# A change to a kernel

A Trainium2 kernel in raw Bass. Each change is traced through the code before it is run; then its result is given, and at the end why.

## The inputs

From the reference program:

~~~python
D_MODEL = 1024
BATCH = 1
SEQ = 512
DEPTH = 2
HEAD_DIM = 64
N_Q_HEADS = 8
N_KV_HEADS = 2
GQA_GROUP = N_Q_HEADS // N_KV_HEADS
WINDOW = 128
ROPE_THETA = 10000.0
RET_HEADS = 4
RET_QK_DIM = 128
RET_V_DIM = 2 * RET_QK_DIM
RET_CHUNK = 128
RET_THETA = 10000.0
D_FF = 4 * D_MODEL
EPS = 1e-6
ATT_Q = N_Q_HEADS * HEAD_DIM
ATT_KV = N_KV_HEADS * HEAD_DIM
RET_QK = RET_HEADS * RET_QK_DIM
RET_V = RET_HEADS * RET_V_DIM
SPLIT_SIZES = (ATT_Q, ATT_KV, ATT_KV, RET_QK, RET_QK, RET_V, RET_V, D_MODEL, D_MODEL)
W_IN = sum(SPLIT_SIZES)
SPLIT_POINTS = tuple(int(v) for v in np.cumsum(SPLIT_SIZES)[:-1])
CHUNK = 64
Q_BLOCK = 128
ATT_HEADS = 8
ATT_HEAD_DIM = 64
IDX_HEADS = 8
IDX_DIM = 64
TOPK_MAX = 256
ROPE_THETA_2 = 500000.0
ROPE_FRACTION_DIV = 4
GLA_HEADS = 4
GLA_DK = 128
GLA_DV = 256
GLA_GATE_RANK = 16
GLA_TAU = 16.0
D_FF_2 = 2816
CONV_WIDTH = 3
LN_EPS = 1e-5
DN_ALPHA = (2.0 * DEPTH) ** 0.25
DN_BETA = (8.0 * DEPTH) ** -0.25
IDXQ_WIDTH = IDX_HEADS * IDX_DIM
def setup_inputs(seed=0):
    out = dict(first_inputs(seed))
    for name, value in second_inputs(seed + 1).items():
        if name != "x":
            out[name + "_2"] = value
    return out
def setup_inputs(seed=0):
    import zlib
    import numpy as np
    out = dict(_drawn_inputs(seed))
    spreads = {}
    factors = {'sinks': 6.766,
     'gla_b_gate_2': 4.4,
     'gla_norm_g_2': 8.0,
     'b_mix_out_2': 2.699,
     'conv_b_2': 6.002}
    for name, (base, spread) in spreads.items():
        noise = np.random.default_rng([zlib.crc32(name.encode()), seed]).standard_normal(out[name].shape)
        drawn = base * np.exp(spread * noise) if base else spread * noise
        out[name] = __import__('jax').numpy.asarray(drawn.astype(out[name].dtype))
    for name, factor in factors.items():
        out[name] = (out[name] * factor).astype(out[name].dtype)
    return out
~~~

## The kernel

This version passes the check below. Parts that the changes do not touch are left out, as marked.

~~~python
from contextlib import ExitStack
import numpy as np
import concourse.bass as bass
from concourse import mybir
F32 = mybir.dt.float32
F32R = mybir.dt.float32r
I32 = mybir.dt.int32
ALU = mybir.AluOpType
ACT = mybir.ActivationFunctionType
AX = mybir.AxisListType.X
P = 128
D = 1024
S = 512
DEPTH = 2
KD = D // P
NB = S // P
# ... lines 17 to 27 left out
GLA_HEADS, GLA_DK, GLA_DV, GLA_RANK, GLA_TAU = 4, 128, 256, 16, 16.0
# ... lines 29 to 41 left out
def _stream(i):
# ... lines 43 to 61 left out
    for l in range(DEPTH):
        w = i["w_in_2"][l]
        aq, ak, av, iq, ik, iw, gq, gk, gv, glr, gr, ga, gb = np.split(
# ... lines 65 to 70 left out
        gvp, grp = _cols(gv), _cols(gr)
        out += [gvp[0]]
        for h in range(GLA_HEADS - 1):
            out += [gvp[h + 1], grp[h]]
        out += [grp[GLA_HEADS - 1]]
# ... lines 76 to 106 left out
CA = dict(ident=0, ones=128, decay=512, xi=1024, zeta=1536, mask=1540)
CB = dict(ident=0, ones=128, later=384, total=512, inv=514)
CW = 1796
# ... lines 110 to 151 left out
    def after(self, *names, own=True):
        need = {}
        for name in names:
            if name is None or (name not in self.marks and not self.marks.get("complete")):
                continue
            who, n = self.marks[name]
            need[who] = max(need.get(who, 0), n)
        if own:
            need[self.name] = self.n
        for who, n in need.items():
            if n > 0:
                self.eng.wait_ge(self.sems[who], n)
    def done(self, instruction, *name):
        instruction.then_inc(self.sem, 1)
        self.n += 1
        if name:
            self.marks[name if len(name) > 1 else name[0]] = (self.name, self.n)
def program(nc, stream, x_in, consts_in, rot_in, vec_in, wgate_in, pos_in, out, marks):
    ctx = ExitStack()
    with ctx:
# ... lines 172 to 189 left out
        CT = sb("ct", [P, CW])
        ROT = sb("rotary", [P, 2, S])
        VEC = sb("vec", [P, 2, VW])
        ST = sb("stats", [P, 108])
        WG = sb("w_gate", [32, S])
        PS = ctx.enter_context(nc.psum_tensor("ps", [P, 8, S], F32))
# ... lines 196 to 221 left out
        def at_b(l):
            n = DEPTH * NPA + NPB * l
            return dict(iq=n, misc=n + 2, q=n + 3, k=n + 5, v=n + 7, ga=n + 9, gq=n + 13, gk=n + 15, wa=n + 16,
                        gv=n + 19, gb=n + 27, wb=n + 31, wo=n + 35, ff=n + 39)
# ... lines 226 to 231 left out
        def _(sp):
# ... lines 233 to 247 left out
        def _(pool):
# ... lines 249 to 279 left out
        def pairs_a(l):
            out = []
            for i in range(16):
                n, j = i // 4, i % 4
                k0, nk = max(n - 1, 0), min(n + 1, 2)
                out.append(dict(nk=nk * P, q=AR[:, j, n * P:(n + 1) * P], k=AR[:, 4, k0 * P:(k0 + nk) * P],
                                v=lambda kb, k0=k0: AR[:, 5, (k0 + kb) * P:(k0 + kb + 1) * P],
                                mask=CT[:, 1796 - nk * P:1796], sink=2 * j,
# ... lines 288 to 290 left out
        def pairs_b(l):
            out = []
            for i in range(16):
                b, j = i // 4, i % 4
                out.append(dict(nk=(b + 1) * P, q=AR[:, j, b * P:(b + 1) * P], k=AR[:, 4 + j, 0:(b + 1) * P],
                                v=lambda kb, j=j: AR[:, 14 + kb, 2 * j * 64:(2 * j + 2) * 64],
                                mask=mask_b(b), sink=None,
                                ready=[("b", l, "roped", 7)] + [("read", "b", l, "av", p, m) for p in range(2) for m in range(2)],
# ... lines 299 to 313 left out
        def run(work, n=1):
            for _ in range(n):
                next(work, None)
# ... lines 317 to 335 left out
        def _(pe):
# ... lines 337 to 350 left out
            def gemm_tiles(n, kt, ms, xh, xl, ready, name, halves=False):
                s = n % 2
                pe.wait_ge(lo_ready, n + 3)
                for m in range(ms):
# ... lines 355 to 365 left out
                    bank_reader[b] = ("read",) + name(m)
# ... lines 367 to 369 left out
            def gemm(*args):
                for _ in gemm_tiles(*args):
                    pass
            def gemm_first(n, kt, ms, xh, xl, ready, name):
# ... lines 374 to 378 left out
                for k in range(kt):
                    T.after(ready(k), own=False)
                    for m in range(ms):
# ... lines 382 to 384 left out
                        if k == kt - 1:
                            T.done(mm, *name(m))
                            bank_reader[banks[m]] = ("read",) + name(m)
                marks[("panel", n)] = marks[name(ms - 1)]
            def gemm_tok(*args):
                for _ in tok_tiles(*args):
                    pass
            def tok_tiles(n, ready, name, halves=False):
                s = n % 2
                pe.wait_ge(lo_ready, n + 3)
                for t in range(NB):
                    if t % 2 == 0:
                        b = next_bank(name(t // 2))
                        T.after(bank_reader[b], own=False)
                    for k in range(KD):
                        if t == 0:
                            T.after(ready(k), own=False)
                        ps = PS[:, b, (t % 2) * 256:(t % 2) * 256 + 256]
                        xh, xl = XH[:, k, t * P:(t + 1) * P], XL[:, k, t * P:(t + 1) * P]
                        wh, wl = WH[:, s, k * 256:(k + 1) * 256], WL[:, s, k * 256:(k + 1) * 256]
                        pe.matmul(ps, xh, wh, start=(k == 0), stop=False)
                        pe.matmul(ps, xl, wh, start=False, stop=False)
                        mm = pe.matmul(ps, xh, wl, start=False, stop=(k == KD - 1))
                    if t % 2:
                        T.done(mm, *name(t // 2))
                        bank_reader[b] = ("read",) + name(t // 2)
                        if t == NB - 1:
                            marks[("panel", n)] = marks[name(1)]
                    if t % 2 or halves:
                        yield
            def tok_pair(n, name, ready, t, l):
                for p in range(2):
                    yield from tok_tiles(n + p, ready, lambda m: (t, l, name, p, m))
            def column_sums(src, kt, bank, ready, after, name):
                T.after(*after, own=False)
                for k in range(kt):
                    T.after(ready(k), own=False)
                    mm = pe.matmul(PS[:, bank, :], CT[:, 128:256], src(k), start=(k == 0), stop=(k == kt - 1))
                    T.done(mm, *name, k)
                marks[name] = marks[name + (kt - 1,)]
            def token_sums(acc, bank, ready, name):
                T.after(ready, bank_reader[bank], own=False)
                for c in range(NB):
                    mm = pe.matmul(PS[:, bank, c:c + 1], acc[:, c * P:(c + 1) * P], CT[:, 128:129], start=True, stop=True)
                T.done(mm, *name)
            def keep_clock(bank, n):
                T.after(bank_reader[bank], own=False)
                for _ in range(2 * n):
                    pe.matmul(PS[:, bank, 0:2 * P], CT[:, 128:256], CT[:, 0:256], start=True, stop=True)
            def spread(bank, ready, name):
                T.after(ready, bank_reader[bank], own=False)
                for c in range(NB):
                    mm = pe.matmul(PS[:, bank, c * P:(c + 1) * P], ST[:, 104 + c:105 + c].broadcast_to([P, P]), CT[:, 0:128],
# ... lines 438 to 446 left out
            def attention(pairs, l, t, fillers):
# ... lines 448 to 455 left out
                def transposes(i):
                    nk = pairs[i]["nk"]
                    T.after((t, l, "p", i), *[(t, l, "pt_read", i - 1)] if i else bank_reader[6:8], own=False)
                    for v in range(2):
                        for c in range(0, nk, P):
                            mm = pe.transpose(PS[:, 6 + v, c:c + P], probs(i, nk)[:, v, c:c + P], CT[:, 0:128])
# ... lines 462 to 473 left out
                run(fillers, pieces(t)[0])
                scores(2)
                for i in range(16):
# ... lines 477 to 479 left out
                    run(fillers, pieces(t)[i + 1])
# ... lines 481 to 483 left out
                for _ in fillers:
                    pass
# ... lines 486 to 492 left out
            def mixer_gemms(l, w, t, gates):
                ring[0] = 4
                for _ in gates:
                    pass
# ... lines 497 to 501 left out
            def ffn(l, t, ff, groups, kt, base_t, base_d, base_h, h_ready, behind_panel=None, behind_tile=None):
# ... lines 503 to 505 left out
                def first_up():
# ... lines 507 to 511 left out
                    for k, j in steps:
                        if j == 0:
                            T.after(h_ready(k), own=False)
# ... lines 515 to 519 left out
                def up(g, s):
                    n = up_panel(ff, g, per)
                    slot = (up_panel(ff, s if isinstance(g, int) else s + 2, per)) % 2
                    for p in range(2):
                        pe.wait_ge(lo_ready, n + p + 3)
                        if isinstance(g, int) and g == 0 and p == 0:
                            if l or t == "b":
                                pe.wait_ge(up_read, base_t)
                            for k in range(KD):
                                T.after(h_ready(k), own=False)
# ... lines 530 to 593 left out
            for l in range(DEPTH):
# ... lines 595 to 598 left out
                h_ready = lambda k: (t, l, "h_lo", k)
                gemm_first(w["q"], KD, 2, XH, XL, h_ready, lambda m: (t, l, "q", m))
                gemm(w["kv"], KD, 2, XH, XL, h_ready, lambda m: (t, l, "q", 4 + m))
                T.after("consts_a", own=False)
                gemm(w["q"] + 2, KD, 2, XH, XL, h_ready, lambda m: (t, l, "q", 2 + m))
                T.after(("read", t, l, "q", 5), bank_reader[6], own=False)
                for n in range(NB):
                    mm = pe.transpose(PS[:, 6, n * P:(n + 1) * P], AR[:, 18, n * P:(n + 1) * P], CT[:, 0:128])
                T.done(mm, t, l, "v_tok")
                def retention_tiles(p, halves=False):
                    return gemm_tiles(w["rq"] + p, KD, 2, XH, XL, h_ready, lambda m: (t, l, "rqk", 2 * p + m), halves)
                for _ in retention_tiles(0):
                    pass
                bank_reader[6] = (t, l, "v_read")
                def fillers():
                    for p in range(1, 4):
                        yield from retention_tiles(p, True)
                    for p in range(4):
                        yield from gemm_tiles(w["ga"] + p, KD, 2, XH, XL, h_ready, lambda m: (t, l, "ga", 2 * p + m), True)
                    yield from tok_tiles(w["rv0"], h_ready, lambda m: (t, l, "rv", 0, m), True)
# ... lines 619 to 624 left out
                def fillers():
                    for h in range(RET_HEADS):
                        yield from gemm_tiles(w["rv"] + 2 * h + 1, KD, 2, XH, XL, h_ready, lambda m: (t, l, "rg", h, m))
                        if h + 1 < RET_HEADS:
                            yield from tok_tiles(w["rv"] + 2 * h + 2, h_ready, lambda m: (t, l, "rv", h + 1, m))
# ... lines 630 to 633 left out
                fill = fillers()
                for h in range(RET_HEADS):
                    q, k, v = AR[:, 6 + h, :], AR[:, 10 + h, :], values_a(h).rearrange("p a (b e) -> p (a b) e", b=2)
                    run(fill)
                    T.after((t, l, "r_out_read", h - 1) if h else (t, l, "s_read", 15), own=False)
                    for c in range(NB):
# ... lines 640 to 642 left out
                    for c in range(NB):
                        mm = pe.transpose(PS[:, 5, c * P:(c + 1) * P], k[:, c * P:(c + 1) * P], CT[:, 0:128])
# ... lines 645 to 647 left out
                    run(fill)
                    T.after((t, l, "kz", h), ("read", t, l, "rv", h, 0), ("read", t, l, "rv", h, 1),
                            (t, l, "state", h - 1, 3) if h else (t, l, "pt_read", 15), own=False)
                    for c in range(NB - 1):
# ... lines 652 to 654 left out
                    run(fill, 2 if h + 1 < RET_HEADS else 1)
                    T.after((t, l, "rs_decayed", h), (t, l, "qx", h), (t, l, "state", h, 3), own=False)
                    for e in range(2):
                        for c in range(NB):
# ... lines 659 to 666 left out
                run(fill)
# ... lines 668 to 680 left out
            for l in range(DEPTH):
                w, t = at_b(l), "b"
                T.after("consts_b", own=False)
                h_ready = lambda k: (t, l, "x_lo", k)
                for i in range(3):
                    (gemm if i else gemm_first)(w["iq"] + i, KD, 2, XH, XL, h_ready, lambda m: (t, l, "q", tiles_b(i)[m]))
                T.after(("read", t, l, "q", 13), bank_reader[6], own=False)
                for n in range(NB):
                    mm = pe.transpose(PS[:, 6, n * P:(n + 1) * P], AR[:, 18, n * P:(n + 1) * P], CT[:, 0:128])
# ... lines 690 to 699 left out
                for i in range(3, 7):
                    work = gemm_tiles(w["iq"] + i, KD, 2, XH, XL, h_ready, lambda m: (t, l, "q", tiles_b(i)[m]))
                    for j in tiles_b(i):
                        run(work)
                        for u in dots_behind(j):
                            dots(u)
                    run(work)
                bank_reader[4] = bank_reader[5] = (t, l, "dots_read", 10)
                bank_reader[6] = bank_reader[7] = (t, l, "dots_read", 11)
                for _ in tok_pair(w["v"], "av", h_ready, t, l):
                    pass
                for p in range(2):
                    gemm(w["ga"] + p, KD, 2, XH, XL, h_ready, lambda m: (t, l, "ga", 2 * p + m))
                def fillers():
                    for p in range(2, 4):
                        yield from gemm_tiles(w["ga"] + p, KD, 2, XH, XL, h_ready, lambda m: (t, l, "ga", 2 * p + m), True)
                    for p in range(2):
                        yield from gemm_tiles(w["gq"] + p, KD, 2, XH, XL, h_ready, lambda m: (t, l, "gq", 2 * p + m), True)
                    yield from tok_tiles(w["gk"], h_ready, lambda m: (t, l, "gk", 0, m), True)
                attention(pairs_b(l), l, t, fillers())
                T.after((t, l, "glr"), ("w_gate", l), own=False)
                for n in range(NB):
                    T.after((t, l, "s_read", 15) if n < 2 else (t, l, "pt_read", 15), own=False)
                    T.done(pe.matmul(PS[:, 4 + n, :], AR[0:32, 13, n * P:(n + 1) * P], WG[:, :],
                                     start=True, stop=True), t, l, "gate", n)
                for p in range(2):
                    (gemm if p else gemm_first)(w["wa"] + p, 4, 4, YH, YL, lambda k: (t, l, "ao_lo", k),
                                                lambda m: (t, l, "wa", 4 * p + m))
                gemm_tok(w["wa"] + 2, h_ready, lambda m: (t, l, "gk", 1, m))
# ... lines 729 to 745 stand in the diff
                    for h in range(GLA_HEADS):
                        if h + 1 < GLA_HEADS:
                            yield from tok_tiles(w["gv"] + 2 * h + 1, h_ready, lambda m: (t, l, "gv", h + 1, m))
                        yield from gemm_tiles(w["gv"] + min(2 * h + 2, 7), KD, 2, XH, XL, h_ready, lambda m: (t, l, "gr", h, m))
                    yield from gates
                def variance(h):
                    column_sums(lambda e: TMP[:, 0, :], 1, 3, lambda e: (t, l, "o_sq_sum", h),
                                [(t, l, "o_ms_read", h - 1) if h else bank_reader[3]], (t, l, "o_ms", h))
# ... lines 754 to 760 stand in the diff
                        if c % 2 == 0:
                            T.after((t, l, "state", h, c - 2) if c else ((t, l, "state", h - 1, 6) if h else bank_reader[2]),
                                    own=False)
                        T.done(pe.matmul(kv_bank(h, c),
                                         AR[hp:hp + 64, 4 + c // 2, h * P:(h + 1) * P],
                                         v[hp:hp + 64, c // 2, :], start=True, stop=True), t, l, "gkv", h, c)
                    kv(0)
                    kv(1)
                    for c in range(8):
                        T.after((t, l, "state", h, c), (t, l, "o_out_read", h - 1) if h and c == 0 else None, own=False)
                        for e in range(2):
                            mm = pe.matmul(PS[:, 6 + e, c * 64:(c + 1) * 64],
                                           AR[:, 12, (c % 2) * 256 + e * P:(c % 2) * 256 + (e + 1) * P],
                                           YSCR[:, KD + 4 + h, c * 64:(c + 1) * 64], start=True, stop=True)
                        T.done(mm, t, l, "g_out", h, c)
                        if c % 2 == 0 and c + 2 < 8:
                            kv(c + 2)
                            kv(c + 3)
                        if c % 2:
                            run(fill)
                        if c == 1 and h:
                            variance(h - 1)
                run(fill, 2)
                variance(GLA_HEADS - 1)
# ... lines 785 to 805 left out
        def _(act):
# ... lines 807 to 826 left out
            def read(name, dst, func=ACT.Copy, *after, **kw):
                A.after(name, *after)
                A.done(act.activation(dst, bank_of(*name), func, **kw), *(("read",) + name))
# ... lines 830 to 840 left out
            def root(sums, n, eps, name, after):
                A.after(*after)
                e = 96 if eps == EPS else 97
                A.done(act.activation(TMP[:, 3, :], sums, ACT.Sqrt, scale=1.0 / n, bias=ST[:, e:e + 1]), *name)
            def attention(pairs, l, t, fillers):
                def exponentials(i):
                    U, c, pr = pairs[i], 8 * (i % 2), probs(i, pairs[i]["nk"])
                    A.after((t, l, "negmax", i))
                    for v in range(2):
                        if v:
                            A.after()
                        A.done(act.activation(pr[:, v, :], pr[:, v, :], ACT.Exp, bias=ST[:, c + 2 + v:c + 3 + v],
                                              scale=-1.0, accum_out=ST[:, c + 4 + v:c + 5 + v]), t, l, "exp", i)
                    if U["sink"] is not None:
                        A.after()
                        A.done(act.activation(ST[:, c + 6:c + 8], ST[:, c + 6:c + 8], ACT.Exp), t, l, "exp", i)
# ... lines 857 to 865 left out
                run(fillers, tiles_in(t, -1))
                for i in range(17):
# ... lines 868 to 873 left out
                    if i < 16:
                        run(fillers, tiles_in(t, i))
# ... lines 876 to 878 left out
                for _ in fillers:
                    pass
            def gate_reads(l, w, t):
                for p in range(4):
                    hi(w["gb"] + p + 1)
                    for m in range(2):
                        j = 2 * p + m
                        free = (t, l, "r_gated", 3, 1) if j >= 6 else (t, l, "r_ms", 3) if j in (2, 3) else (t, l, "r_gated", 2, 1)
                        read((t, l, "gb", j), SB[:, j, :], ACT.Sigmoid, free if t == "a" else None)
                        yield
            def mixer_gemms(l, w, t, gates, squared=iter(())):
                rot = next_rot(l, t)
                if rot is not None:
                    run(gates, 1)
                    if t == "a":
                        const_dma(act, CT[:, 256:CW], consts_in[1, :, 256:CW], "consts_b")
                        run(gates, 2)
                    const_dma(act, AR[:, 12, :].bitcast(I32), pos_in, ("pos", rot))
                for _ in gates:
                    pass
# ... lines 899 to 913 left out
                for p in range(3):
                    hi(w["wo"] + p + 1)
                    if p:
                        run(squared, 2)
                hi_own(t, l, w["ff"])
                run(squared, 2)
# ... lines 920 to 1017 left out
            def warm_root():
                A.after("eps")
                A.done(act.activation(ST[:, 98:99], ST[:, 96:97], ACT.Sqrt))
            def token_root(bank, ready, name):
                A.after(ready)
                A.done(act.activation(ST[:, 100:104], PS[:, bank, 0:NB], ACT.Sqrt, scale=1.0 / D, bias=ST[:, 96:97]), *name)
            def norm(t, l, which, squared, bank, second_panel, to_x=False):
                for _ in squared:
                    pass
                if (t, l, which) == ("a", 0, "n1"):
                    const_dma(act, CT[:, 256:CW], consts_in[0, :, 256:CW], "consts_a")
# ... lines 1029 to 1037 left out
            const_dma(act, CT[:, 0:256], consts_in[0, :, 0:256], "ident_ones")
            const_dma(act, VEC[:, 0, :], vec_in[0], "vec0")
            for l in range(DEPTH):
# ... lines 1041 to 1048 left out
                for m in range(2):
                    read((t, l, "q", m), AR[:, m, :])
                hi(w["kv"] + 1)
                read((t, l, "q", 4), AR[:, 4, :])
                read((t, l, "q", 5), AR[:, 18, :])
                hi(w["q"] + 3)
                for m in range(2, 4):
                    read((t, l, "q", m), AR[:, m, :])
                A.after((t, l, "v_tok"))
                A.done(act.activation(AR[:, 5, :], PS[:, 6, :], ACT.Copy), t, l, "v_read")
                def retention_reads(p):
                    hi(w["rq"] + p + 1)
                    for m in range(2):
                        read((t, l, "rqk", 2 * p + m), AR[:, 6 + 2 * p + m, :])
                        yield
                def filler_reads():
                    for p in range(1, 4):
                        yield from retention_reads(p)
                    for p in range(4):
                        hi(w["ga"] + p + 1)
                        for m in range(2):
                            read((t, l, "ga", 2 * p + m), G[:, 2 * p + m, :], ACT.Sigmoid)
# ... lines 1071 to 1073 left out
                    for m in range(2):
                        read((t, l, "rv", 0, m), values_a(0)[:, m, :])
                        yield
                for _ in retention_reads(0):
                    pass
# ... lines 1079 to 1084 left out
                def rv_reads(h):
                    hi(w["rv"] + 2 * h + 1)
                    for m in range(2):
                        read((t, l, "rv", h, m), values_a(h)[:, m, :], ACT.Copy, (t, l, "ao_lo", 3),
# ... lines 1089 to 1091 left out
                def retention_fill_reads():
                    for h in range(RET_HEADS):
                        hi(w["rv"] + 2 * h + 2)
                        for m in range(2):
                            read((t, l, "rg", h, m), rg_unit(h, m), ACT.Silu,
                                 (t, l, "r_gated", h - 2, m) if h >= 2 else (t, l, "r_out", h - 1, 1) if h else None)
# ... lines 1098 to 1102 left out
                reads = retention_fill_reads()
                for h in range(RET_HEADS + 1):
                    run(reads)
                    if h < RET_HEADS:
                        A.after((t, l, "rkt", h), (t, l, "kv", h - 1) if h else (t, l, "pt", 15))
                        z = CA["zeta"] + h
                        A.done(act.activation(TMP[:, 1, :], PS[:, 5, :], ACT.Copy, scale=CT[:, z:z + 1]), t, l, "kz", h)
                    if h:
                        root(PS[:, 3, :], RET_V, EPS, (t, l, "r_ms_read", h - 1), [(t, l, "r_ms", h - 1), "eps"])
                    run(reads)
                    if h:
                        for e in range(2):
                            i = 2 * (h - 1) + e
                            split_hi(YH[:, i, :], AR[:, 18 + e, :], [(t, l, "r_gated", h - 1, e), (t, l, "wa", 7)],
                                     (t, l, "r_hi", i))
                    if h < RET_HEADS:
                        run(reads, 2 if h + 1 < RET_HEADS else 1)
# ... lines 1120 to 1126 left out
                squared = norm_squares(t, l, "n2", lambda k: ("read", t, l, "wo", k))
                mixer_gemms(l, w, t, gates, squared)
                def stream_hi(k):
                    A.after(("read", t, l, "wo", k), (t, l, "wo", 7))
                    g = VA["g_mlp"] + k
                    A.done(act.activation(XH[:, k, :], X[:, k, :], ACT.Copy, scale=VEC[:, l % 2, g:g + 1]), t, l, "h2_hi", k)
                run(squared)
# ... lines 1134 to 1138 left out
                for _ in squared:
                    pass
# ... lines 1141 to 1150 left out
            for l in range(DEPTH):
# ... lines 1152 to 1158 left out
                for i in range(7):
                    if i:
                        hi(w["iq"] + i + 1)
                    for j in tiles_b(i):
                        read((t, l, "q", j), AR[:, j if j < 13 else 18, :])
# ... lines 1164 to 1166 left out
                def tok_read(name, p, m):
                    u0 = (14 if name == "av" else 4) + 2 * m
                    A.after((t, l, name, p, m))
                    A.done(act.activation(AR[:, u0:u0 + 2, p * 256:(p + 1) * 256],
                                          bank_of(t, l, name, p, m).rearrange("p (a b) -> p a b", a=2), ACT.Copy),
                           "read", t, l, name, p, m)
# ... lines 1173 to 1176 left out
                def gate_a_reads(p):
                    hi(w["ga"] + p + 1)
                    for m in range(2):
                        read((t, l, "ga", 2 * p + m), G[:, 2 * p + m, :], ACT.Sigmoid)
                        yield
                for p in range(2):
                    for _ in gate_a_reads(p):
                        pass
                def filler_reads():
                    for p in range(2, 4):
                        yield from gate_a_reads(p)
                    for p in range(2):
                        hi(w["gq"] + p + 1)
                        for m in range(2):
                            read((t, l, "gq", 2 * p + m), YSCR[:, KD + 4 + 2 * p + m, :])
                            if (p, m) == (1, 1):
                                hi(w["wa"])
                            yield
                    for m in range(2):
                        tok_read("gk", 0, m)
                        yield
                attention(pairs_b(l), l, t, filler_reads())
                hi(w["wa"] + 1)
                for n in range(NB):
                    A.after((t, l, "gate", n))
                    A.done(act.activation(TMP[:, n, :], PS[:, 4 + n, :], ACT.Abs), t, l, "gate_abs", n)
                for n in range(NB):
                    A.after((t, l, "gate_abs", n), own=False)
                    A.done(act.activation(TMP[:, n, :], TMP[:, n, :], ACT.Exp, scale=-1.0), t, l, "gate_exp", n)
                for n in range(NB):
                    A.after((t, l, "gate_exp", n), own=False)
                    A.done(act.activation(TMP[:, n, :], TMP[:, n, :], ACT.Ln, bias=1.0), t, l, "soft", n)
                for p in range(1, 3):
                    hi(w["wa"] + p + 1)
                for m in range(2):
                    tok_read("gk", 1, m)
# ... lines 1213 to 1222 stand in the diff
                    for m in range(2):
                        A.after((t, l, "gv_mean", h, m), (t, l, "g_out", h - 2, 7) if h >= 2 else None)
                        for c in range(2):
                            e, mean = slice(256 * c, 256 * c + 256), 4 * (h % 2) + 2 * m + c
                            A.done(act.activation(AR[:, 14 + 2 * (h % 2) + m, e], bank_of(t, l, "gv", h, m)[:, e],
                                                  ACT.Identity, bias=ST[:, mean:mean + 1]), "read", t, l, "gv", h, m)
                        yield
                gates = gate_reads(l, w, t)
                def filler_reads():
                    for h in range(GLA_HEADS):
                        if h + 1 < GLA_HEADS:
                            yield from gv_reads(h + 1)
# ... lines 1235 to 1241 stand in the diff
                    for e in range(2):
                        A.after((t, l, "o_copied", h, e), (t, l, "kd", 3), (t, l, "o_ms", h - 1) if h else None)
                        A.done(act.activation(TMP[:, e, :], AR[:, 18 + e, :], ACT.Square), t, l, "o_sq", h, e)
                def gla_hi(h):
# ... lines 1246 to 1254 stand in the diff
                    run(reads)
                    if h:
                        root(PS[:, 3, :], GLA_DV, LN_EPS, (t, l, "o_ms_read", h - 1), [(t, l, "o_ms", h - 1), "eps"])
                    run(reads)
                    run(reads)
                    if h:
                        gla_hi(h - 1)
                    if h < GLA_HEADS:
                        for e in range(2):
                            A.after((t, l, "g_out", h, 7), (t, l, "r_lo", 2 * h - 1) if h else None)
                            A.done(act.activation(AR[:, 18 + e, :], PS[:, 6 + e, :], ACT.Copy, scale=GLA_DK ** -0.5),
                                   t, l, "o_copied", h, e)
                        marks[(t, l, "o_out_read", h)] = ("act", A.n)
                        run(reads)
                mixer_gemms(l, w, t, gates)
                for which, gain in (("ln1", VB["ln1_g"]), ("ln2", VB["ln2_g"])):
                    warm_root()
                    for _ in squares(lambda k: X[:, k, :], KD, lambda k: YSCR[:, k, :], lambda k: (t, l, which + "_centered", k),
                            lambda k: None, (t, l, which + "_sq")):
                        pass
                    A.after((t, l, which + "_token_ms"), "eps")
                    A.done(act.activation(ST[:, 100:104], ST[:, 100:104], ACT.Sqrt, scale=1.0 / D, bias=ST[:, 97:98]),
# ... lines 1277 to 1298 left out
        def _(dve):
            V = Steps(dve, "dve", sems["dve"], marks, sems)
            dve.sem_inc(down_added, CREDIT)
            V.done(dve.memset(ST[:, 96:97], EPS))
            V.done(dve.memset(ST[:, 97:98], LN_EPS), "eps")
# ... lines 1304 to 1306 left out
            def rope(x, swap, name, after, part=TMP[:, 2, :]):
                V.after(*after)
                V.done(dve.stream_shuffle(part, x, swap))
                V.after()
                V.done(dve.tensor_tensor(part, part, ROT[:, 1, :], ALU.mult))
# ... lines 1312 to 1314 left out
                V.done(dve.tensor_tensor(x, x, part, ALU.add), *name)
# ... lines 1316 to 1328 left out
            def token_inverse(t, l, which):
                V.after((t, l, which + "_root"))
                V.done(dve.reciprocal(ST[:, 104:108], ST[:, 100:104]), t, l, which + "_inverse")
# ... lines 1332 to 1350 left out
            def attention(pairs, l, t, steps):
                def maxima(i):
# ... lines 1353 to 1355 left out
                    for v in range(2):
                        least = ST[:, 16 + U["sink"] + v:17 + U["sink"] + v] if U["sink"] is not None else -TAKEN
                        V.done(dve.tensor_tensor_reduce(pr[:, v, :], U["mask"], PS[:, 4 + v, 0:nk], -(HD ** -0.5), least,
                                                        ALU.add, ALU.min, ST[:, c + 2 + v:c + 3 + v]), t, l, "s_read", i)
                    marks[(t, l, "negmax", i)] = ("dve", V.n)
                    if U["sink"] is not None:
                        V.after()
                        V.done(dve.tensor_tensor(ST[:, c + 6:c + 8], ST[:, c + 2:c + 4],
                                                 ST[:, 16 + U["sink"]:18 + U["sink"]], ALU.subtract), t, l, "negmax", i)
                def normalise(i):
# ... lines 1366 to 1368 left out
                    if U["sink"] is not None:
                        V.done(dve.tensor_tensor(ST[:, c + 4:c + 6], ST[:, c + 4:c + 6], ST[:, c + 6:c + 8], ALU.add))
                        V.after()
                    V.done(dve.reciprocal(ST[:, c:c + 2], ST[:, c + 4:c + 6]))
                    V.after()
                    V.done(dve.tensor_tensor(pr, pr, ST[:, c:c + 2].unsqueeze(2).broadcast_to([P, 2, nk]), ALU.mult),
# ... lines 1375 to 1377 left out
                for i in range(16):
                    run(steps, rounds(i) if t == "b" else min(i, 1))
# ... lines 1380 to 1385 left out
            def branch_gate(l, t):
                for m in range(8):
                    V.after((t, l, "wa", m), ("read", t, l, "ga", m))
                    V.done(dve.tensor_tensor(G[:, m, :], G[:, m, :], bank_of(t, l, "wa", m), ALU.mult),
                           "read", t, l, "wa", m)
            def angles(l):
# ... lines 1392 to 1395 left out
                V.done(dve.tensor_scalar(angle, angle, CT[:, 514:515], None, ALU.mult))
# ... lines 1397 to 1400 left out
                for part in (6.28125, 2 * np.pi - 6.28125):
                    V.after()
                    V.done(dve.scalar_tensor_tensor(angle, turns, -part, angle, ALU.mult, ALU.add))
                V.after()
                V.done(dve.tensor_scalar(angle, angle, -3.1415925, 3.1415925, ALU.max, ALU.min), "b", l, "angle")
            def rot_tables(l):
                V.after(("b", l, "sines"))
                V.done(dve.tensor_scalar(ROT[:, 1, :], ROT[:, 1, :], CT[:, 515:516], None, ALU.mult))
# ... lines 1409 to 1412 left out
            def mixer_gemms(l, t):
# ... lines 1414 to 1416 left out
                for m in range(8):
                    V.after((t, l, "wb", m), ("read", t, l, "gb", m))
                    V.done(dve.tensor_tensor(SB[:, m, :], SB[:, m, :], bank_of(t, l, "wb", m), ALU.mult),
                           "read", t, l, "wb", m)
# ... lines 1421 to 1427 left out
                for m in range(8):
                    V.after((t, l, "wo", m), (t, l, "x_scaled", m) if t == "b" else None)
                    V.done(dve.tensor_tensor(X[:, m, :], X[:, m, :], bank_of(t, l, "wo", m), ALU.add), "read", t, l, "wo", m)
                    if m >= 2 and (t == "b" or m < 7):
                        run(adding)
# ... lines 1433 to 1438 left out
                for _ in adding:
                    pass
            def ffn(l, t, groups, kt, base_t, base_d, base_h, adding):
# ... lines 1442 to 1489 left out
                def down(gc, gi, i):
                    g = gc + gi * i
                    for m in range(8):
# ... lines 1493 to 1495 left out
                        if gi == 0 and gc == groups - 1 and m >= 2:
                            if t == "b":
                                dve.wait_ge(down_added, CREDIT + base_d + 8 * g + m)
                            run(adding)
# ... lines 1500 to 1511 left out
                for _ in adding:
                    pass
            for l in range(DEPTH):
# ... lines 1515 to 1517 left out
                if l == 0:
                    run(square_sums(t, l, "n1"), KD)
# ... lines 1520 to 1523 left out
                V.done(dve.tensor_scalar(ST[:, 16:24], VEC[:, l % 2, o:o + 8], -1.0, None, ALU.mult))
                for j in (0, 1, 4, 2, 3):
                    rope(AR[:, j, :], SWAP_A, (t, l, "roped", j), [("read", t, l, "q", j), ("rot", l, 0)])
                def retention_ropes():
                    for j in range(8):
                        rope(AR[:, 6 + j, :], SWAP_R, (t, l, "roped", 5 + j), [("read", t, l, "rqk", j), ("rot", l, 1)],
# ... lines 1530 to 1533 left out
                def per_chunk(c0):
                    return CT[:, c0:c0 + P].unsqueeze(1).broadcast_to([P, NB, P])
                def chunks(ap):
                    return ap.rearrange("p (c i) -> p c i", c=NB)
                for h in range(RET_HEADS + 1):
# ... lines 1539 to 1541 left out
                    if h < RET_HEADS:
                        dec, xi = CA["decay"] + h * P, CA["xi"] + h * P
# ... lines 1544 to 1549 left out
                    if h:
                        inverse_root([(t, l, "r_ms_read", h - 1)])
                        for e in range(2):
                            V.after((t, l, "r_copied", h - 1, e))
                            V.done(dve.tensor_tensor(AR[:, 18 + e, :], AR[:, 18 + e, :], TMP[:, 3, :], ALU.mult))
                            V.after(("read", t, l, "rg", h - 1, e))
                            V.done(dve.tensor_tensor(AR[:, 18 + e, :], AR[:, 18 + e, :], rg_unit(h - 1, e), ALU.mult),
                                   t, l, "r_gated", h - 1, e)
# ... lines 1558 to 1575 left out
            for l in range(DEPTH):
                t = "b"
                V.after("vec2" if l == 0 else "vec3")
                def rope_b(j):
                    rope(AR[:, j, :], SWAP_B, (t, l, "roped", j), [("read", t, l, "q", j), (t, l, "rot_tables")],
# ... lines 1581 to 1583 left out
                iw = ST[:, 32:64].rearrange("p (n h) -> p n h", n=NB)
                V.after((t, l, "iw"))
                V.done(dve.tensor_scalar(iw, PS[:, 6, :].rearrange("p (n c) -> p n c", n=NB)[:, :, 32:40], 8 ** -0.5, None,
# ... lines 1587 to 1596 left out
                def weigh(i):
                    b = 1 + i // 4
                    sc = mask_b(b)
                    for u in (2 * i, 2 * i + 1):
# ... lines 1601 to 1603 left out
                        wcol = ST[:, 32 + 8 * b + h:33 + 8 * b + h]
# ... lines 1605 to 1615 left out
                def top_k():
                    for b in range(1, NB):
                        sc, other, best = mask_b(b), AR[:, 12, 0:(b + 1) * P], ST[:, 24:32]
                        for r in range(TOPK // 8):
                            src, dst = (sc, other) if r % 2 == 0 else (other, sc)
                            V.after((t, l, "dots", 11))
                            V.done(dve.max(best, src))
                            V.after()
                            V.done(dve.match_replace(dst, best, src, TAKEN))
                            if r == TOPK // 8 - 1:
                                V.after()
                                V.done(dve.tensor_scalar(sc, sc, TAKEN, NEG, ALU.not_equal, ALU.mult), t, l, "mask", b)
                            yield
                selection = top_k()
                run(selection, 2 * (TOPK // 8))
                attention(pairs_b(l), l, t, selection)
                for n in range(NB):
                    V.after((t, l, "soft", n), (t, l, "ao_hi", 3))
                    V.done(dve.scalar_tensor_tensor(AR[:, 8 + n, :], PS[:, 4 + n, :], 0.0, TMP[:, n, :],
                                                    ALU.min, ALU.subtract), t, l, "la", n)
                branch_gate(l, t)
                for n in range(NB):
                    V.after((t, l, "decay_read", n), *[("read", t, l, "gk", p, n // 2) for p in range(2)])
                    V.done(dve.tensor_tensor(AR[:, 4 + n, :], AR[:, 4 + n, :], TMP[:, n, :], ALU.mult), t, l, "kd", n)
# ... lines 1640 to 1646 stand in the diff
                    else:
                        V.done(dve.scalar_tensor_tensor(new, old, ST[:, 64 + 8 * h + c:65 + 8 * h + c], ps,
                                                        ALU.mult, ALU.add), t, l, "state", h, c)
                def value_mean(h, m):
                    mean = ST[:, 4 * (h % 2) + 2 * m:4 * (h % 2) + 2 * m + 2]
                    V.after((t, l, "gv", h, m), ("read", t, l, "gv", h - 2, m) if h >= 2 else None)
                    V.done(dve.tensor_reduce(mean, bank_of(t, l, "gv", h, m).rearrange("p (c e) -> p c e", c=2), AX, ALU.add))
                    V.after()
                    V.done(dve.tensor_scalar(mean, mean, -1.0 / GLA_DV, None, ALU.mult), t, l, "gv_mean", h, m)
                def gate(h):
                    for e in range(2):
                        g = VB["gla_g"] + 2 * h + e
                        V.after((t, l, "o_sq", h, e))
                        V.done(dve.scalar_tensor_tensor(AR[:, 18 + e, :], AR[:, 18 + e, :], VEC[:, l % 2, g:g + 1],
                                                        TMP[:, 3, :], ALU.mult, ALU.mult))
                        V.after(("read", t, l, "gr", h, e))
                        V.done(dve.tensor_tensor(AR[:, 18 + e, :], AR[:, 18 + e, :], AR[:, 8 + 2 * (h % 2) + e, :], ALU.mult),
# ... lines 1664 to 1669 stand in the diff
                            state(h, c)
                    if h:
                        V.after((t, l, "o_sq", h - 1, 0), (t, l, "o_sq", h - 1, 1))
                        V.done(dve.tensor_tensor(TMP[:, 0, :], TMP[:, 0, :], TMP[:, 1, :], ALU.add), t, l, "o_sq_sum", h - 1)
# ... lines 1674 to 1681 stand in the diff
                        state(h, 4)
                        state(h, 5)
                    if h + 1 < GLA_HEADS:
                        value_mean(h + 1, 1)
                    if h:
                        gate(h - 1)
                    if h < GLA_HEADS:
                        state(h, 6)
                        state(h, 7)
                    if h:
# ... lines 1692 to 1697 stand in the diff
                        ffn(l, t, FF2_GROUPS, 2, *bases(t, l), x_sums(t, l, "ln2"))
                    for k in range(KD):
                        V.after((t, l, which + "_mean"), own=False)
                        V.done(dve.scalar_tensor_tensor(X[:, k, :], PS[:, 4, :], -1.0 / D, X[:, k, :], ALU.mult, ALU.add),
                               t, l, which + "_centered", k)
                    for c in range(NB):
                        V.after((t, l, which + "_ms"), own=False)
                        V.done(dve.tensor_tensor_reduce(TMP[:, 3, c * P:(c + 1) * P], CT[:, 0:128],
                                                        PS[:, 5, c * P:(c + 1) * P], 1.0, 0.0, ALU.mult, ALU.add,
                                                        ST[:, 100 + c:101 + c]), t, l, which + "_token_ms")
                    token_inverse(t, l, which)
                    for k in range(KD + 1):
                        if k < KD:
                            V.after((t, l, which + "_sq", k), (t, l, which + "_spread"), own=False)
                            g = (VB["ln1_g"] if which == "ln1" else VB["ln2_g"]) + k
                            V.done(dve.scalar_tensor_tensor(X[:, k, :], X[:, k, :], VEC[:, l % 2, g:g + 1], PS[:, 7, :],
                                                            ALU.mult, ALU.mult), t, l, which + "_scaled", k)
                        j = k - 1
                        if k and (which == "ln1" or l + 1 < DEPTH):
                            b = (VB["ln1_b"] if which == "ln1" else VB["ln2_b"]) + j
                            V.after((t, l, which + "_hi", j), own=False)
# ... lines 1719 to 1722 left out
def kernel(**inputs):
# ... lines 1724 to 1736 left out
    def build(marks):
        nc = bacc.Bacc("TRN2", target_bir_lowering=False, num_devices=1)
        args = [nc.dram_tensor(n, a.shape, mybir.dt.from_np(a.dtype), kind="ExternalInput").ap() for n, a in arrays.items()]
        args.append(nc.dram_tensor("y_t", (D, S), F32, kind="ExternalOutput").ap())
# ... lines 1741 to 1748 left out
~~~

## The check

Each version is built for the chip and then run in the instruction-level simulator with its race detector on. The run must end, and the outputs must be finite and agree with the reference within bounds. A version can fail by a data race, a semaphore race, a deadlock, NaN or inf, wrong values, a read of memory that it has not written, or a refusal by the build. The simulator fills memory that was never written with NaN and refuses most reads of bytes that still belong to an earlier tile.

## Change 1, to the kernel above

~~~diff
--- before.py
+++ after.py
@@ -729,17 +729,25 @@
                 def decay(n):
                     T.done(pe.matmul(PS[:, decay_bank(n), :], CT[:, 384:512], AR[:, 8 + n, :], start=True, stop=True),
                            t, l, "decay", n)
+                def totals(part):
+                    for h in range(2 * part, 2 * part + 2):
+                        for n in range(NB):
+                            mm = pe.matmul(PS[:, 6, h * 8 + 2 * n:h * 8 + 2 * n + 2], AR[:, 8 + n, h * P:(h + 1) * P],
+                                           CT[:, 512:514], start=True, stop=True)
+                    T.done(mm, t, l, "totals", part)
                 T.after((t, l, "la", 3), own=False)
-                for n in range(NB - 1):
+                for n in range(2):
                     decay(n)
-                for h in range(GLA_HEADS):
-                    for n in range(NB):
-                        mm = pe.matmul(PS[:, 6, h * 8 + 2 * n:h * 8 + 2 * n + 2], AR[:, 8 + n, h * P:(h + 1) * P],
-                                       CT[:, 512:514], start=True, stop=True)
-                T.done(mm, t, l, "totals")
+                totals(0)
+                decay(2)
                 T.after((t, l, "decay_read", 0), own=False)
                 decay(3)
-                gemm_tok(w["gv"], h_ready, lambda m: (t, l, "gv", 0, m))
+                first_values = tok_tiles(w["gv"], h_ready, lambda m: (t, l, "gv", 0, m))
+                run(first_values)
+                T.after((t, l, "totals_read", 0), own=False)
+                totals(1)
+                for _ in first_values:
+                    pass
                 ring[0] = 2
                 gates = gate_tiles(l, w, t)
                 def fillers():
@@ -754,7 +762,9 @@
                 fill = fillers()
                 for h in range(GLA_HEADS):
                     v = AR[:, 14 + 2 * (h % 2):16 + 2 * (h % 2), :].rearrange("p a (b e) -> p (a b) e", b=2)
-                    T.after(("read", t, l, "gv", h, 0), ("read", t, l, "gv", h, 1), (t, l, "totals_read"),
+                    if h == 0:
+                        run(fill)
+                    T.after(("read", t, l, "gv", h, 0), ("read", t, l, "gv", h, 1), (t, l, "totals_read", 1),
                             (t, l, "kd", 3), own=False)
                     def kv(c):
                         hp = 64 * (c % 2)
@@ -1213,10 +1223,14 @@
                 def decay_read(n):
                     A.after((t, l, "decay", n), (t, l, "la", 3))
                     A.done(act.activation(TMP[:, n, :], PS[:, decay_bank(n), :], ACT.Exp), t, l, "decay_read", n)
-                for n in range(NB - 1):
-                    decay_read(n)
-                A.after((t, l, "totals"))
-                A.done(act.activation(ST[:, 64:96], PS[:, 6, 0:32], ACT.Exp), t, l, "totals_read")
+                def totals_read(part):
+                    c = 16 * part
+                    A.after((t, l, "totals", part))
+                    A.done(act.activation(ST[:, 64 + c:80 + c], PS[:, 6, c:c + 16], ACT.Exp), t, l, "totals_read", part)
+                decay_read(0)
+                decay_read(1)
+                totals_read(0)
+                decay_read(2)
                 decay_read(3)
                 def gv_reads(h):
                     hi(w["gv"] + max(2 * h, 1))
@@ -1235,7 +1249,7 @@
                         hi(w["gv"] + min(2 * h + 3, 8))
                         for m in range(2):
                             read((t, l, "gr", h, m), AR[:, 8 + 2 * (h % 2) + m, :], ACT.Silu,
-                                 (t, l, "r_gated", h - 2, m) if h >= 2 else (t, l, "totals"))
+                                 (t, l, "r_gated", h - 2, m) if h >= 2 else (t, l, "totals", 1))
                             yield
                     yield from gates
                 def gla_squares(h):
@@ -1246,9 +1260,13 @@
                     for e in range(2):
                         split_hi(YH[:, 2 * h + e, :], AR[:, 18 + e, :], [(t, l, "r_gated", h, e), (t, l, "wa", 7)],
                                  (t, l, "r_hi", 2 * h + e))
-                for _ in gv_reads(0):
+                values = gv_reads(0)
+                run(values)
+                totals_read(1)
+                for _ in values:
                     pass
                 reads = filler_reads()
+                run(reads)
                 for h in range(GLA_HEADS + 1):
                     if h:
                         gla_squares(h - 1)
@@ -1640,7 +1658,7 @@
                 def state(h, c):
                     ps = kv_bank(h, c)
                     new, old = AR[:, 12, (c % 2) * 256:(c % 2) * 256 + 256], AR[:, 12, ((c + 1) % 2) * 256:((c + 1) % 2) * 256 + 256]
-                    V.after((t, l, "gkv", h, c | 1), (t, l, "totals_read"),
+                    V.after((t, l, "gkv", h, c | 1), (t, l, "totals_read", 1),
                             (t, l, "g_out", h, c - 2) if c >= 2 else ((t, l, "g_out", h - 1, c + 6) if h else None))
                     if c == 0:
                         V.done(dve.tensor_copy(new, ps), t, l, "state", h, c)
@@ -1664,6 +1682,7 @@
                                t, l, "r_gated", h, e)
                 value_mean(0, 0)
                 value_mean(0, 1)
+                value_mean(1, 0)
                 for h in range(GLA_HEADS + 1):
                     for c in range(2):
                         if h < GLA_HEADS:
@@ -1674,8 +1693,6 @@
                     for c in range(2, 4):
                         if h < GLA_HEADS:
                             state(h, c)
-                    if h + 1 < GLA_HEADS:
-                        value_mean(h + 1, 0)
                     if h:
                         inverse_root([(t, l, "o_ms_read", h - 1)])
                     if h < GLA_HEADS:
@@ -1692,6 +1709,8 @@
                         for e in range(2):
                             i = 2 * (h - 1) + e
                             lo(YL[:, i, :], AR[:, 18 + e, :], YH[:, i, :], [(t, l, "r_hi", i)], (t, l, "r_lo", i))
+                    if h + 2 < GLA_HEADS:
+                        value_mean(h + 2, 0)
                 mixer_gemms(l, t)
                 for which in ("ln1", "ln2"):
                     if which == "ln2":
~~~

### Trace

1. The diff, in order.
   - PE prologue: `totals` is split into two parts in bank 6 (columns 0-15, then 16-31). Part 0 goes between decay 1 and decay 2. Part 1 goes between the two tiles of `gv` 0, behind `totals_read` 0.
   - PE head loop: one extra `run(fill)` before head 0, and the kv wait moves to `totals_read` 1.
   - ACT: `totals_read` is split over ST 64-79 and ST 80-95.
   - ACT `gr` read: it waits on `totals` 1.
   - ACT: `totals_read(1)` goes between the two `gv` 0 reads, and one extra `run(reads)` comes before the head loop.
   - DVE `state`: it waits on `totals_read` 1.
   - DVE: `value_mean(1, 0)` goes before the loop, the `value_mean(h + 1, 0)` ahead of `inverse_root` is removed, and `value_mean(h + 2, 0)` is added at the end of the trips with `h + 2 < GLA_HEADS`.

2. Totals, part 0. For `part` 0, h is 0 and 1, so the columns are 0 to 15. ACT reads `c:c + 16` = 0:16 into ST 64:80. For `part` 1, h is 2 and 3, so the columns are 16 to 31, read into ST 80:96. `state` takes ST column 64 + 8h + c, which peaks at 64 + 24 + 7 = 95. The shapes and names agree: every old waiter on `totals_read` now names part 1, and ACT runs part 1 after part 0, so that wait covers both.

3. Can PE write bank 6 while ACT reads it? Before `totals(1)` stands `T.after((t, l, "totals_read", 0), own=False)`, so the read of columns 0:16 has finished. The next writer of bank 6 is `g_out` of head 0. It waits on `state(0, 0)`, which waits on `totals_read` 1. The Trainium skill's PSUM page forbids two engines in one bank and quadrant at once; these two waits keep them apart. Each totals matmul has start=True and nothing accumulates, so the cleared written bits hurt no group.

4. Are the `la` rows kept until `totals(1)` has read them? Rows AR 8-11 are overwritten by the `gr` reads (`8 + 2 * (h % 2) + m`). For h = 0 and 1 those wait on `("totals", 1)`, which PE issues after all four decays and both parts. The skill's tensor page says matmuls complete in program order, so that wait covers the decay reads too. This place closes.

5. Does the prologue block itself? PE runs `gv` tile (0,0), waits for `totals_read` 0, runs `totals(1)`, then runs tile (0,1). ACT runs `totals_read(0)` ahead of decays 2 and 3, so that wait is met. Its `gv` read (0,0) needs `value_mean(0, 0)`, which needs tile (0,0) and, queued ahead of it on DVE, the decay reads that ACT has already run. Its `totals_read(1)` then needs only PE. No ring forms here.

6. The extra fill. PE takes `gv` (1,0) before `kv(0)`. DVE's early `value_mean(1, 0)` waits for that tile. ACT's extra `run(reads)` runs `hi(gv + 2)` and reads (1,0) after that mean. The mean goes to ST 4:6, apart from head 0's ST 0:4. The trip into the loop works.

7. The fillers are now one item ahead inside the loop. ACT items come in the order gv(1,0), gv(1,1), gr(0,0), gr(0,1), gv(2,0), gv(2,1), gr(1,0), and so on, since `gv_reads` and the `gr` loop yield once per m. ACT trip h = 0 makes four runs: three before the copy and one after. With one taken before the loop, trip 0 takes gv(1,1), gr(0,0), gr(0,1) and, after `o_copied`, gv(2,0). The first run of trip 1 therefore takes gv(2,1). In the old order it took gv(2,0).

8. PE order for the same items. Trip 0 runs gv(1,1) at c = 1, gr(0,0) at c = 3, gr(0,1) at c = 5 and gv(2,0) at c = 7. Trip 1 runs gv(2,1) at c = 1 and then `variance(0)`. DVE's `value_mean(2, 0)` at the end of trip 0 needs gv(2,0) and the read of gv(0,0). Both are reachable, so ACT's gv(2,0) read completes.

9. Is the first read of trip 1 reachable? ACT trip 1, in program order:
   - `gla_squares(0)`, which needs `o_copied` of head 0, already done.
   - `run(reads)`, which is gv(2,1). Its first wait is `A.after((t, l, "gv_mean", h, m), ...)` with h = 2, m = 1.
   - `root(PS[:, 3, :], ..., (t, l, "o_ms_read", 0), ...)`, which stands after that run.

10. Where does DVE produce `gv_mean` (2,1)? DVE trip 1 goes states 0 and 1; `o_sq_sum` 0; states 2 and 3; `inverse_root([(t, l, "o_ms_read", h - 1)])` with h - 1 = 0; states 4 and 5; then `value_mean(h + 1, 1)`, which is `value_mean(2, 1)`. So the mean stands behind `inverse_root`, and `inverse_root` is handed the mark that ACT's `root` of head 0 sets. The body of `inverse_root` is left out, but its argument is a list of marks to wait on, and its work inverts the root in TMP 3 that `root` writes.

11. The ring: ACT's gv(2,1) read waits for DVE's mean (2,1). DVE's mean is queued behind `inverse_root`. `inverse_root` waits for `o_ms_read` 0. ACT issues `o_ms_read` 0 only after the gv(2,1) read. Each queue runs in order, as the skill states strict FIFO for ScalarE and VectorE, so nothing can overtake.

12. Could the wait be dropped or met some other way? `after` skips a name only while marks are incomplete. With a complete table it waits for the absolute DVE count of `value_mean(2, 1)`, which is greater than the count of `inverse_root`. No other DVE increment can come while that queue is blocked. In the old code the first run of trip 1 was gv(2,0), whose mean preceded `inverse_root`, and gv(2,1) was read after `root`, so no ring existed.

13. The remaining place: ST 0:2 is rewritten by `value_mean(2, 0)` behind the read of gv (0,0), and AR 14 is rewritten behind `g_out` (0,7). Both are ordered.

14. Weighing: the bank, row and statistics reuse closes. The ring between ACT and DVE in trip 1 of layer 0 of the second half holds on every schedule and comes before any output. The forecast is that the run stops with ACT and DVE waiting for each other.

Verdict before the run: it deadlocks (chance of passing: 3 in 100).

### Result

The version deadlocked.

~~~text
DeadlockException: Deadlock detected!
simulate(): machine quiescent with 42 timeline(s) still parked — deadlock:
  core 0 I-17634: parked on SemWait { wait: SyncWait { sync_type: semaphore, id: 115, ant_name: Some("dve_done"), wait_mode: sem_ge_imm, wait_value: Some(901), wait_reg: None }, receive_overhead_ns: 4 }
  core 0 I-206: parked on SemWait { wait: SyncWait { sync_type: semaphore, id: 102, ant_name: Some("hi_ready"), wait_mode: sem_ge_reg, wait_value: None, wait_reg: Some("Pool_tmp_203") }, receive_overhead_ns: 35 }
  core 0 I-22427: parked on SemWait { wait: SyncWait { sync_type: semaphore, id: 114, ant_name: Some("act_done"), wait_mode: sem_ge_imm, wait_value: Some(587), wait_reg: None }, receive_overhead_ns: 11 }
  core 0 I-24914: parked on SemWait { wait: SyncWait { sync_type: semaphore, id: 103, ant_name: Some("lo_ready"), wait_mode: sem_ge_reg, wait_value: None, wait_reg: Some("SP_tmp_64") }, receive_overhead_ns: 0 }
  core 0 I-9442: parked on SemWait { wait: SyncWait { sync_type: semaphore, id: 115, ant_name: Some("dve_done"), wait_mode: sem_ge_imm, wait_value: Some(898), wait_reg: None }, receive_overhead_ns: 29 }
[cut]
~~~

## Trying a fix

Step 11 found it. In the cut message, 901 fits `value_mean(2, 1)`, wanted by ACT, and `act_done` 587 fits `o_ms_read` 0, wanted by `inverse_root`. The 898, three lower, fits `state(1, 4)`, on which PE waits. The repair has to put that mean ahead of `inverse_root`.

~~~diff
--- before.py
+++ after.py
@@ -1694,4 +1694,6 @@
                         if h < GLA_HEADS:
                             state(h, c)
+                    if h + 1 < GLA_HEADS:
+                        value_mean(h + 1, 1)
                     if h:
                         inverse_root([(t, l, "o_ms_read", h - 1)])
@@ -1699,6 +1701,4 @@
                         state(h, 4)
                         state(h, 5)
-                    if h + 1 < GLA_HEADS:
-                        value_mean(h + 1, 1)
                     if h:
                         gate(h - 1)
~~~

PE issues the tile (h + 1, 1) at `c == 1`, and it needs only states 0 and 1 and earlier reads, so the moved mean can finish before `root`. Trips 2 and 3 close the same way. The mean's columns still wait for their old reader. The risk left is the gate reads, now one item earlier: `SB` has left-out storage and no wait in half "b". That weighs little against the closed ring. Chance of passing: 85 in 100.

The patched version passed the check.

The pass confirms that the moved mean cures the ring in the simulator; the patched version was not run on a chip. All of the change stays; states 4 and 5 now queue behind the mean's tile. "has to put" is too strong: by the printed lines, `root` ahead of the first `run(reads)` would break the ring too (not run). Trip 3 makes no mean. The `SB` risk was a guess.

## Why change 1 failed

The rule is that of the code's in-order waits: an instruction queued behind a wait cannot meet it. The Trainium skill's tensor engine page gives ACT and DVE strict FIFO queues, so a chip would hang too (not run). Before change 1 the first read of trip 1 had its mean ahead of `inverse_root`, and the second read stood after `root`.

The trace in hindsight. The forecast was right, by the real cause; steps 7 to 11 decided it. Step 12 is false in "skips a name only while marks are incomplete": `name is None` is skipped always. The ring does not depend on it. Step 10 rested on the left-out body of `inverse_root`, taking its argument as marks to wait on; the parked `act_done` wait fits that. The deadlock, together with the pass of the patched version, which differs only by the moved lines, settles that the ring stops the run. The patched version keeps the split totals and the early fill, so the closings in steps 2 to 6 agree with its pass in the simulator.

To carry over. When a filler generator is advanced by one item on an in-order engine, list which item now falls before each fixed instruction there, and check that its producer on the other engine does not stand behind a wait for that same instruction.
